# A change to a kernel

A Trainium2 kernel in Tile for eight cores. Each change is traced through the code before it is run; then its result is given, and at the end why.

## The inputs

From the reference program:

~~~python
D_MODEL = 1024
BATCH = 1
SEQ = 256
DEPTH = 1
DEC_BATCH = 1
DEC_SEQ = 1024
PAST_LEN = 128
GLA_HEADS = 4
GLA_DK = 64
GLA_DV = 128
GLA_QK_WIDTH = GLA_HEADS * GLA_DK
GLA_WIDTH = GLA_HEADS * GLA_DV
GLA_GATE_RANK = 16
GLA_GATE_TAU = 16.0
GLA_CHUNK = 64
RWKV_HEAD = 64
RWKV_WIDTH = D_MODEL - GLA_WIDTH
RWKV_HEADS = RWKV_WIDTH // RWKV_HEAD
RWKV_DECAY_RANK = 64
RWKV_AAA_RANK = 64
RWKV_GATE_RANK = 128
RWKV_GN_EPS = 64e-5
MIX_WIDTH = GLA_WIDTH + RWKV_WIDTH
GLA_SPLITS = (GLA_QK_WIDTH, GLA_QK_WIDTH, GLA_WIDTH, GLA_WIDTH, GLA_GATE_RANK, GLA_GATE_RANK)
RWKV_SPLITS = (RWKV_WIDTH, RWKV_WIDTH, RWKV_WIDTH, RWKV_DECAY_RANK, RWKV_DECAY_RANK, RWKV_AAA_RANK, RWKV_GATE_RANK)
GLA_COLS = sum(GLA_SPLITS)
RWKV_COLS = sum(RWKV_SPLITS)
IN_COLS = GLA_COLS + RWKV_COLS
D_FF = 2816
MEM_TOKENS = 256
MEM_HEADS = 4
MEM_HEAD_DIM = D_MODEL // MEM_HEADS
LN_EPS = 1e-5
DEEPNORM_ALPHA = (2.0 * DEPTH) ** 0.25
DEEPNORM_BETA = (8.0 * DEPTH) ** -0.25
~~~

The reference program's inputs, by name, type and shape, before any split over the cores:

~~~text
x_prompt: bfloat16 [1, 256, 1024]
x_sample: bfloat16 [1, 1024, 1024]
mem_prompt: bfloat16 [1, 256, 1024]
mem_sample: bfloat16 [1, 256, 1024]
ffn1_w_in: bfloat16 [1, 1024, 5632]
ffn1_w_out: bfloat16 [1, 2816, 1024]
ln_ffn1_g: bfloat16 [1, 1024]
ln_ffn1_b: bfloat16 [1, 1024]
mix_w_in: bfloat16 [1, 1024, 3424]
gla_gate_up_fwd: bfloat16 [1, 16, 256]
gla_gate_b_fwd: bfloat16 [1, 256]
gla_gate_up_bwd: bfloat16 [1, 16, 256]
gla_gate_b_bwd: bfloat16 [1, 256]
gla_norm_g: bfloat16 [1, 512]
rwkv_mu_prev: bfloat16 [1, 1856]
rwkv_mu_next: bfloat16 [1, 1856]
rwkv_w0_fwd: bfloat16 [1, 512]
rwkv_w_up_fwd: bfloat16 [1, 64, 512]
rwkv_w0_bwd: bfloat16 [1, 512]
rwkv_w_up_bwd: bfloat16 [1, 64, 512]
rwkv_a0: bfloat16 [1, 512]
rwkv_a_up: bfloat16 [1, 64, 512]
rwkv_g_up: bfloat16 [1, 128, 512]
rwkv_k_k: bfloat16 [1, 512]
rwkv_k_a: bfloat16 [1, 512]
rwkv_r_k: bfloat16 [1, 8, 64]
rwkv_lnx_g: bfloat16 [1, 512]
rwkv_lnx_b: bfloat16 [1, 512]
mix_w_out: bfloat16 [1, 1024, 1024]
ln_mix_g: bfloat16 [1, 1024]
ln_mix_b: bfloat16 [1, 1024]
mem_ln_g: bfloat16 [1, 1024]
mem_ln_b: bfloat16 [1, 1024]
ca_w_q: bfloat16 [1, 1024, 1024]
ca_w_kv: bfloat16 [1, 1024, 2048]
ca_w_o: bfloat16 [1, 1024, 1024]
ln_ca_g: bfloat16 [1, 1024]
ln_ca_b: bfloat16 [1, 1024]
ffn2_w_in: bfloat16 [1, 1024, 5632]
ffn2_w_out: bfloat16 [1, 2816, 1024]
ln_ffn2_g: bfloat16 [1, 1024]
ln_ffn2_b: bfloat16 [1, 1024]
~~~

## The kernel

This version passes the check below. Parts that the changes do not touch are left out, as marked.

~~~python
import math
import numpy as np
import ml_dtypes
from concourse import mybir
import concourse.bass as bass
from concourse.replica_groups import get_cc_xor_peer_info
ACT = mybir.ActivationFunctionType
ALU = mybir.AluOpType
BF = mybir.dt.bfloat16
F32 = mybir.dt.float32
HF = mybir.dt.float16
U16 = mybir.dt.uint16
P = 128
GROUPS = [list(range(8))]
ALPHA = 2.0 ** 0.25
NT = 164
NFF = 22
DECAY_SCALE = -math.exp(-0.5)
DUMP = None
def dump(name, ap):
    if DUMP is not None:
        DUMP(name, ap)
def input_shard_spec():
    return {}
def _consts():
    cols, parts, off = {}, [], 0
    def add(name, a):
        nonlocal off
        full = np.zeros((P, a.shape[1]), np.float32)
        full[: a.shape[0]] = a
        cols[name] = (off, a.shape[1])
        parts.append(full)
        off += a.shape[1]
    i = np.arange(P)
    r, c = i[:, None], i[None, :]
    add("ident", np.eye(P))
    add("ones1k", np.full((P, P), 1.0 / 1024))
    blk = (r // 64 == c // 64).astype(np.float32)
    add("blk64", blk)
# ... lines 40 to 46 left out
    strict = [(r < c).astype(np.float32), (r > c).astype(np.float32)]
    r3, c3 = np.arange(32)[:, None], np.arange(32)[None, :]
    incl3 = [(r3 <= c3) * 1.0, (r3 >= c3) * 1.0]
    strict3 = [(r3 < c3) * 1.0, (r3 > c3) * 1.0]
# ... lines 51 to 57 left out
    for l in range(7):
# ... lines 59 to 61 left out
        add(f"lv{l}_1", lo.T)
    return cols, np.concatenate(parts, 1).astype(ml_dtypes.bfloat16)
def kernel(tc, ins, outs):
    nc = tc.nc
    V, S, T, G = nc.vector, nc.scalar, nc.tensor, nc.gpsimd
    ccols, cdata = _consts()
    cdram = nc.inline_tensor(cdata, name="consts_tab")
    pm = np.ones((8, P, 2), np.float32)
    pm[0, :, 0] = 0
    pm[7, :, 1] = 0
    mdram = nc.inline_tensor(pm, name="edge_tab")
    pid = nc.sync.partition_id()
    pida = nc.scalar.partition_id()
    pidg = nc.gpsimd.partition_id()
    from contextlib import ExitStack
    es = ExitStack()
    with es:
        pool = es.enter_context(tc.sbuf_pool(name="main", bufs=1))
        wpool = es.enter_context(tc.sbuf_pool(name="wts", bufs=1))
        psp = es.enter_context(tc.psum_pool(name="ps", bufs=1))
        def ps(shape, dt=F32, tag="ps", bufs=8):
            return psp.tile(shape, dt, name="ps_" + tag, tag=tag, bufs=bufs)
        def sb(shape, dt, name, tag=None, bufs=1):
            return pool.tile(shape, dt, name=name, tag=tag or name, bufs=bufs)
        def wtile(shape, name):
            return wpool.tile(shape, BF, name=name, tag="w", bufs=5)
        def mm(out, lhsT, rhs, start=True, stop=True, **kw):
            T.matmul(out, lhsT, rhs, start=start, stop=stop, **kw)
        X, XP = ins["x_sample"][0], ins["x_prompt"][0]
        ct = sb([P, cdata.shape[1]], BF, "consts")
        nc.scalar.dma_start(out=ct[:, 0:P], in_=cdram[:, 0:P])
        xs = [sb([P, 1024], BF, f"xs{t}", tag=("sgS", "Tm")[t]) for t in range(2)]
        xp = [sb([36, 1024], BF, f"xp{t}", tag=("sgP", "TT")[t]) for t in range(2)]
        nc.sync.dma_start(out=xs[0][:], in_=X[bass.ds(pid * 128, 128), :])
        nc.sync.dma_start(out=xs[1][:], in_=X[bass.ds(((pid + 9 - 2 * (pid % 2)) % 8) * 128, 128), :])
        for t, (eng, q) in enumerate(((nc.scalar, pida), (nc.gpsimd, (pidg + 9 - 2 * (pidg % 2)) % 8))):
            eng.dma_start(out=xp[t][1:33, :], in_=XP[bass.ds(q * 32, 32), :])
            eng.dma_start(out=xp[t][0:1, :], in_=XP[bass.ds((q * 32 + 255) % 256, 1), :])
            eng.dma_start(out=xp[t][33:34, :], in_=XP[bass.ds((q * 32 + 32) % 256, 1), :])
            eng.dma_start(out=xp[t][34:35, :], in_=X[bass.ds((q * 128 + 1023) % 1024, 1), :])
            eng.dma_start(out=xp[t][35:36, :], in_=X[bass.ds((q * 128 + 128) % 1024, 1), :])
        nc.scalar.dma_start(out=ct[:, P:], in_=cdram[:, P:])
        def C(name):
            o, n = ccols[name]
            return ct[:, o : o + n]
        edge = sb([P, 2], F32, "edge")
        nc.scalar.dma_start(out=edge[:], in_=mdram[bass.ds(pida, 1), :, :].rearrange("o p c -> (o p) c"))
        def ffn_in_load(w, c):
            wt = wtile([P, 8, 2, 256], "win")
            for h in range(2):
                nc.sync.dma_start(
                    out=wt[:, :, h, :],
                    in_=w[:, h * 2816 + c * 256 : h * 2816 + (c + 1) * 256].rearrange("(k p) f -> p k f", p=P),
                )
            return wt
        ident = C("ident")
        identH = sb([P, P], HF, "identH")
        G.tensor_copy(identH[:], ident)
        va = sb([P, P], BF, "va")
        vb = sb([P, P], BF, "vb")
# ... lines 122 to 124 left out
        row = [0, 0]
        def vec(which, name, n=None):
            t = (va, vb)[which]
            ap = ins[name][tuple(slice(None) for _ in ins[name].shape)].flatten()
            n = n or ap.shape[0]
            k = n // P
            r0 = row[which]
            G.dma_start(out=t[r0 : r0 + k, :], in_=ap[0 : k * P].rearrange("(r c) -> r c", c=P))
            pcol[name] = (which, r0)
            row[which] += k
        for nme in ["ln_ffn1_g", "ln_ffn1_b", "mem_ln_g", "mem_ln_b", "ln_mix_g", "ln_mix_b", "ln_ca_g", "ln_ca_b",
                    "ln_ffn2_g", "ln_ffn2_b"]:
            vec(0, nme)
        for nme in ["rwkv_mu_prev", "rwkv_mu_next"]:
            ap = ins[nme][tuple(slice(None) for _ in ins[nme].shape)].flatten()
            r0 = row[1]
            G.dma_start(out=vb[r0 : r0 + 13, :], in_=ap[0:1664].rearrange("(r c) -> r c", c=P))
# ... lines 142 to 148 left out
        pvb = sb([P, P], F32, "pvb")
        def pv(name, k=0, n=1, rows=slice(0, P)):
            which, r0 = pcol[name]
            return (pva, pvb)[which][rows, r0 + k : r0 + k + n]
# ... lines 153 to 165 left out
        def ffn(w_in, w_out, xin, n, zout):
            hT = sb([P, NFF, NT], HF, "hT")
            for c in range(11):
                wt = ffn_in_load(w_in, c)
                pg = ps([P, 2, n])
                pu = ps([P, 2, n])
                for which, pp in ((0, pg), (1, pu)):
                    for j in range(2):
                        for k in range(8):
                            mm(pp[:, j, :], wt[:, k, which, j * P : (j + 1) * P], xin(k), k == 0, k == 7)
                sg = sb([P, 2, n], HF, "sg", bufs=2)
                S.activation(sg[:], pg[:], ACT.Silu)
                V.tensor_tensor(hT[:, 2 * c : 2 * c + 2, 0:n], sg[:], pu[:], ALU.mult)
            for c in range(4):
                po = ps([P, 2, n])
                wts = []
                for hh in range(2):
                    wt = wtile([P, 11, 256], "wout")
                    nc.sync.dma_start(out=wt[:], in_=w_out[hh * 1408 : hh * 1408 + 1408, c * 256 : c * 256 + 256].rearrange("(j p) f -> p j f", p=P))
                    wts.append(wt)
                for j2 in range(2):
                    for j in range(NFF):
                        mm(po[:, j2, :], wts[j // 11][:, j % 11, j2 * P : (j2 + 1) * P], hT[:, j, 0:n], j == 0, j == NFF - 1)
                if c == 0:
                    S.preload_act_table_set("natural_log_exp_and_others")
                zout(c, po)
        def layer_norm(z, n, g, b, out, eps):
            sq = sb([P, 8, NT], BF, "lnsq")
            for c in range(4):
                V.tensor_tensor(sq[:, 2 * c : 2 * c + 2, 0:n], z[:, 2 * c : 2 * c + 2, 0:n], z[:, 2 * c : 2 * c + 2, 0:n], ALU.mult)
            s1 = ps([P, n])
            s2 = ps([P, n])
            for k in range(8):
                mm(s1[:], C("ones1k"), z[:, k, 0:n], k == 0, k == 7)
            for k in range(8):
                mm(s2[:], C("ones1k"), sq[:, k, 0:n], k == 0, k == 7)
            mean = sb([P, NT], HF, "lnmean")
            msq = sb([P, NT], F32, "lnmsq")
            var = sb([P, NT], F32, "lnvar")
            rstd = sb([P, NT], HF, "lnrstd")
            V.tensor_copy(mean[:, 0:n], s1[:])
            S.activation(msq[:, 0:n], s1[:], ACT.Square)
            V.scalar_tensor_tensor(var[:, 0:n], s2[:], float(eps), msq[:, 0:n], ALU.add, ALU.subtract)
            V.tensor_scalar(var[:, 0:n], var[:, 0:n], float(eps), None, ALU.max)
            S.activation(var[:, 0:n], var[:, 0:n], ACT.Ln)
            S.activation(rstd[:, 0:n], var[:, 0:n], ACT.Exp, scale=-0.5)
            tt = sb([P, 8, NT], HF, "lnt", tag="lnsq")
            for c in range(4):
                sl = slice(2 * c, 2 * c + 2)
                V.tensor_tensor(tt[:, sl, 0:n], z[:, sl, 0:n], mean[:, 0:n].unsqueeze(1).broadcast_to([P, 2, n]), ALU.subtract)
                V.tensor_tensor(tt[:, sl, 0:n], tt[:, sl, 0:n], rstd[:, 0:n].unsqueeze(1).broadcast_to([P, 2, n]), ALU.mult)
                for k in range(2 * c, 2 * c + 2):
                    V.tensor_scalar(out(k), tt[:, k, 0:n], pv(g, k), pv(b, k), ALU.mult, ALU.add)
        mT = sb([P, 8, 512], HF, "mT", tag="sc")
        wkv = sb([P, 8, 256], BF, "wkv", tag="bkbd")
        kvmine = sb([P, 1024], HF, "kvmine", tag="Ps")
        memt = [sb([P, 1024], BF, f"memt{i}", tag=("Tm", "TT", "Xb", "Bt")[i]) for i in range(4)]
        def mem_load():
            for s4 in range(4):
                src = (ins["mem_prompt"], ins["mem_sample"])[s4 // 2][0]
                nc.sync.dma_start(out=memt[s4][:], in_=src[(s4 % 2) * P : (s4 % 2 + 1) * P, :])
            for hh in range(2):
                nc.sync.dma_start(
                    out=wkv[:, :, hh * P : (hh + 1) * P],
                    in_=ins["ca_w_kv"][0][:, bass.ds(hh * 1024 + pid * P, P)].rearrange("(k p) f -> p k f", p=P),
                )
        def params():
            for t, o in ((va, pva), (vb, pvb)):
                pt = ps([P, P], BF)
                T.transpose(pt[:], t[:], ident)
                V.tensor_copy(o[:], pt[:])
        mud = []
        def mu_diag():
            mp0, mn0 = pcol["rwkv_mu_prev"][1], pcol["rwkv_mu_next"][1]
            cmu = sb([P, 15], F32, "cmu")
            V.tensor_tensor(cmu[:], pvb[:, mp0 : mp0 + 15], pvb[:, mn0 : mn0 + 15], ALU.add)
            V.tensor_scalar(cmu[:], cmu[:], -1.0, 1.0, ALU.mult, ALU.add)
            for j, (t, o) in enumerate(((pvb, mp0), (cmu, 0), (pvb, mn0))):
                dg = sb([P, 15, P], HF, f"diag{j}", tag=("Xb", "WU", "Bt")[j])
                for i in range(15):
                    V.tensor_scalar(dg[:, i, :], identH[:], t[:, o + i : o + i + 1], None, ALU.mult)
                mud.append(dg)
        mag = sb([P, 4, 2], F32, "memag")
        def mem_stats(s4):
            st = sb([P, 2, 6], F32, "memst", bufs=2)
            for hh in range(2):
                V.bn_stats(st[:, hh, :], memt[s4][:, hh * 512 : (hh + 1) * 512])
            V.bn_aggr(mag[:, s4, :], st[:])
        def mem_rstd():
            V.tensor_scalar(mag[:, :, 1], mag[:, :, 1], 1e-5, None, ALU.add)
            S.activation(mag[:, :, 1], mag[:, :, 1], ACT.Ln)
            S.activation(mag[:, :, 1], mag[:, :, 1], ACT.Exp, scale=-0.5)
        def mem_trans(s4):
            mn = sb([P, 1024], HF, "memn", tag=("WU", "bk")[s4 % 2])
            V.tensor_scalar(mn[:], memt[s4][:], mag[:, s4, 0:1], mag[:, s4, 1:2], ALU.subtract, ALU.mult)
            pt = ps([P, 8, P], HF)
            for k in range(8):
                T.transpose(pt[:, k, :], mn[:, k * P : (k + 1) * P], identH[:])
            for k in range(8):
                V.tensor_scalar(mT[:, k, s4 * P : (s4 + 1) * P], pt[:, k, :], pv("mem_ln_g", k), pv("mem_ln_b", k), ALU.mult, ALU.add)
        def mem_kv():
            pk = ps([P, 512])
            for k in range(8):
                mm(pk[:], wkv[:, k, 0:P], mT[:, k, :], k == 0, k == 7)
            S.copy(kvmine[:, 0:512], pk[:])
            pk = ps([P, 4, P])
            for t4 in range(4):
                for k in range(8):
                    mm(pk[:, t4, :], mT[:, k, t4 * P : (t4 + 1) * P], wkv[:, k, P : 2 * P], k == 0, k == 7)
            S.copy(kvmine[:, 512:1024], pk[:].rearrange("p a b -> p (a b)"))
        par = pid % 2
        z1 = sb([P, 8, NT], HF, "z")
        zsend = sb([P, 8, NT], HF, "zsend", tag="bt")
        zrecv = sb([P, 8, NT], HF, "zrecv", tag="kt")
        hT1 = sb([P, 11, 2, NT], HF, "hT1", tag="hT")
        w_in, w_out = ins["ffn1_w_in"][0], ins["ffn1_w_out"][0]
        for c in range(6):
            nj = 2 if c < 5 else 1
            wt = wtile([P, 8, 2, 256], "win")
            for h in range(2):
                nc.sync.dma_start(
                    out=wt[:, :, h, 0 : nj * P],
                    in_=w_in[:, bass.ds(par * 1408 + (h * 2816 + c * 256), nj * P)].rearrange("(k p) f -> p k f", p=P),
                )
            if c == 2:
                mem_load()
            if c == 4:
                params()
            for j in range(nj):
                pg = ps([P, 2, NT])
                pu = ps([P, 2, NT])
                for which, pp in ((0, pg), (1, pu)):
                    for k in range(8):
                        mm(pp[:], wt[:, k, which, j * P : (j + 1) * P], xT[:, k, :, :], k == 0, k == 7)
                sg = sb([P, 2, NT], HF, "sg", bufs=2)
                S.activation(sg[:], pg[:], ACT.Silu)
                V.tensor_tensor(hT1[:, 2 * c + j, :, :], sg[:], pu[:], ALU.mult)
        S.preload_act_table_set("natural_log_exp_and_others")
        for s4 in range(4):
            mem_stats(s4)
        mem_rstd()
        for c in range(4):
            wt = wtile([P, 11, 256], "wout")
            nc.sync.dma_start(out=wt[:], in_=w_out[bass.ds(par * 1408, 1408), c * 256 : c * 256 + 256].rearrange("(j p) f -> p j f", p=P))
            for j2 in range(2):
                po = ps([P, 2, NT])
                for j in range(11):
                    mm(po[:], wt[:, j, j2 * P : (j2 + 1) * P], hT1[:, j, :, :], j == 0, j == 10)
                m = 2 * c + j2
                S.copy(zsend[:, m, :], po[:, 1, :])
                V.scalar_tensor_tensor(z1[:, m, :], po[:, 0, :], 0.5 / ALPHA, xT[:, m, 0, :], ALU.mult, ALU.add)
            if c:
                mem_trans(c - 1)
        with tc.collective(replica_groups=GROUPS, shared_outs=[zrecv[:]], sems=4, alternate_barrier_sems=True) as cc:
            for arm in tc.SwitchCoreId([mybir.EngineType.Pool], n=128):
                peer = get_cc_xor_peer_info(arm.logical, 1, node_id_4=arm.node_id_4)
                for c in range(4):
                    cs = slice(2 * c, 2 * c + 2)
                    cc.remote_dma(zrecv[:, cs, :], zsend[:, cs, :], remote_sem=cc.sems[c], pid=peer.peer_pid,
                                  routing_id=peer.peer_routing_id, dma_engine_mask=peer.peer_dma_mask)
            for c in range(4):
                cc.wait_inc(cc.sems[c], 16, acquire=[zrecv[:, 2 * c : 2 * c + 2, :]])
        mem_trans(3)
        mem_kv()
        for c in range(4):
            cs = slice(2 * c, 2 * c + 2)
            V.scalar_tensor_tensor(z1[:, cs, :], zrecv[:, cs, :], 0.5 / ALPHA, z1[:, cs, :], ALU.mult, ALU.add)
        x1T = sb([P, 8, NT], HF, "x1T")
        layer_norm(z1, NT, "ln_ffn1_g", "ln_ffn1_b", lambda k: x1T[:, k, :], 1e-5 / ALPHA ** 2)
        mu_diag()
        for col, e in ((0, 0), (130, 0), (129, 1), (163, 1)):
            V.tensor_scalar(x1T[:, :, col], x1T[:, :, col], edge[:, e : e + 1], None, ALU.mult)
        dump("x1T", x1T[:])
        def broadcast(dst, src, sems_name, **kw):
            with tc.collective(replica_groups=GROUPS, shared_outs=[dst], sems=1) as cc:
                (recv,) = cc.sems
                inc = cc.remote_dma_broadcast_einops(dst, src, remote_sem=recv, **kw)
                cc.wait_inc(recv, inc, acquire=[dst])
        mw = ins["mix_w_in"][0]
        def wload(src, c0, n):
            wt = wtile([P, 8, 512], "wmix")
            nc.sync.dma_start(out=wt[:, :, 0:n], in_=src[:, c0 : c0 + n].rearrange("(k p) f -> p k f", p=P))
            return wt
        wup = sb([P, 2, 512], BF, "wup")
        G.memset(wup[:], 0.0)
        G.dma_start(out=wup[0:64, 0, :], in_=ins["rwkv_w_up_fwd"][0])
        G.dma_start(out=wup[64:128, 1, :], in_=ins["rwkv_w_up_bwd"][0])
        w0 = sb([P, 2, 512], BF, "w0")
        G.memset(w0[:], 0.0)
        G.dma_start(out=w0[0:1, 0, :], in_=ins["rwkv_w0_fwd"][:, :])
        G.dma_start(out=w0[0:1, 1, :], in_=ins["rwkv_w0_bwd"][:, :])
        gup = sb([32, 2, 256], BF, "gup")
        G.memset(gup[:], 0.0)
        G.dma_start(out=gup[0:16, 0, :], in_=ins["gla_gate_up_fwd"][0])
        G.dma_start(out=gup[16:32, 1, :], in_=ins["gla_gate_up_bwd"][0])
        gb0 = sb([32, 2, 256], BF, "gb0")
        G.memset(gb0[:], 0.0)
        G.dma_start(out=gb0[0:1, 0, :], in_=ins["gla_gate_b_fwd"][:, :])
        G.dma_start(out=gb0[0:1, 1, :], in_=ins["gla_gate_b_bwd"][:, :])
        aup = sb([64, 512], BF, "aup")
        G.dma_start(out=aup[:], in_=ins["rwkv_a_up"][0])
        gateup = sb([P, 512], BF, "gateup")
        G.dma_start(out=gateup[:], in_=ins["rwkv_g_up"][0])
        def proj(pp, wt, c0, m):
            for k in range(8):
                mm(pp, wt[:, k, c0 : c0 + m], x1T[:, k, :], k == 0, k == 7)
        def shift(wt, c0, idx, m, n, out, out_p):
            pp = ps([m, n, NT])
            for j in range(n):
                proj(pp[:, j, :], wt, c0 + j * P, m)
            psb = sb([P, 2, NT], HF, "sh_p", bufs=3)
            S.copy(psb[0:m, 0:n, :], pp[:])
            pq = ps([m, n, 162])
            for j in range(n):
                for o in range(3):
                    mm(pq[:, j, :], mud[o][0:m, idx + j, 0:m], psb[0:m, j, o : o + 162], o == 0, o == 2)
            V.tensor_copy(out, pq[:, :, 0:128])
            V.tensor_copy(out_p, pq[:, :, 130:162])
        def shift1(wt, c0, idx, m, t):
            shift(wt, c0, idx, m, 1, t[:, 0:128].unsqueeze(1), t[:, 128:160].unsqueeze(1))
        S.preload_act_table_set("sigmoid_and_others")
        wt = wtile([P, 8, 512], "wmix")
        nc.sync.dma_start(out=wt[:, :, 0:32], in_=mw[:, 1536:1568].rearrange("(k p) f -> p k f", p=P))
        nc.sync.dma_start(out=wt[:, :, 32:352], in_=mw[:, 3104:3424].rearrange("(k p) f -> p k f", p=P))
        wdT = sb([P, 160], HF, "wdT")
        shift1(wt, 32, 12, P, wdT)
        adT = sb([64, 160], HF, "adT")
        shift1(wt, 160, 13, 64, adT)
        gdT = sb([P, 160], HF, "gdT")
        shift1(wt, 224, 14, P, gdT)
        ggT = sb([32, 160], HF, "ggT")
        pp = ps([32, NT])
        proj(pp[:], wt, 0, 32)
        S.copy(ggT[:, 0:128], pp[:, 1:129])
        S.copy(ggT[:, 128:160], pp[:, 131:163])
        S.activation(wdT[:], wdT[:], ACT.Tanh)
        S.activation(gdT[:], gdT[:], ACT.Sigmoid)
        sgS = sb([P, 2, 512], HF, "sgS")
        sgP = sb([P, 2, 512], HF, "sgP")
        G.memset(sgP[:], 0.0)
        for d in range(2):
            pp = ps([P, 512])
            mm(pp[:], wdT[:, 0:128], wup[:, d, :], True, False)
            mm(pp[:], C("row0"), w0[:, d, :], False, True)
            S.activation(sgS[:, d, :], pp[:], ACT.Sigmoid)
            pp = ps([32, 512])
            mm(pp[:], wdT[:, 128:160], wup[:, d, :], True, False)
            mm(pp[:], C("row0")[:, 0:32], w0[:, d, :], False, True)
            S.activation(sgP[0:32, d, :], pp[:], ACT.Sigmoid)
        aT = sb([P, 4, 160], HF, "aT")
        for i in range(4):
            pp = ps([P, 160])
            mm(pp[:], aup[:, i * P : (i + 1) * P], adT[:])
            S.activation(aT[:, i, :], pp[:], ACT.Sigmoid, bias=pv("rwkv_a0", i))
        gateT = sb([P, 4, 160], HF, "gateT")
        for i in range(4):
            pp = ps([P, 160])
            mm(pp[:], gateup[:, i * P : (i + 1) * P], gdT[:])
            V.tensor_copy(gateT[:, i, :], pp[:])
        def rw_block(c0, idx0, name):
            o = sb([P, 4, 160], HF, name)
            wt = wload(mw, 1568 + c0, 512)
            for i in (0, 2):
                shift(wt, i * P, idx0 + i, P, 2, o[:, i : i + 2, 0:128], o[:, i : i + 2, 128:160])
            return o
        ggn = sb([P, 4, 160], HF, "ggn")
        wt = wload(mw, 1024, 512)
        for i in range(4):
            pp = ps([P, NT])
            proj(pp[:], wt, i * P, P)
            sgm = sb([P, NT], HF, "sgm", bufs=2)
            S.activation(sgm[:], pp[:], ACT.Sigmoid)
            V.scalar_tensor_tensor(ggn[:, i, 0:128], pp[:, 1:129], pv("gla_norm_g", i), sgm[:, 1:129], ALU.mult, ALU.mult)
            V.scalar_tensor_tensor(ggn[:, i, 128:160], pp[:, 131:163], pv("gla_norm_g", i), sgm[:, 131:163], ALU.mult, ALU.mult)
        S.preload_act_table_set("natural_log_exp_and_others")
        laS = sb([P, 2, 256], HF, "laS")
        laP = sb([P, 2, 256], HF, "laP")
        G.memset(laP[:], 0.0)
        for src_, n, out_ in ((ggT[:, 0:128], 128, laS), (ggT[:, 128:160], 32, laP)):
            pp = ps([n, 2, 256])
            for d in range(2):
                mm(pp[:, d, :], src_, gup[:, d, :], True, False)
                mm(pp[:, d, :], C("row0")[0:32, 0:n], gb0[:, d, :], False, True)
            ab = sb([P, 2, 256], F32, "la_ab", bufs=2)
            S.activation(ab[0:n], pp[:], ACT.Abs)
            S.activation(ab[0:n], ab[0:n], ACT.Exp, scale=-1.0)
            S.activation(ab[0:n], ab[0:n], ACT.Ln, bias=1.0)
            V.scalar_tensor_tensor(out_[0:n], pp[:], 0.0, ab[0:n], ALU.min, ALU.subtract)
        krT = rw_block(512, 4, "krT")
        rT = rw_block(0, 0, "rT")
        kkT = sb([P, 4, 160], HF, "kkT")
        kq = sb([P, 4, 160], BF, "kq")
        for i in range(4):
            V.tensor_scalar(kkT[:, i, :], krT[:, i, :], pv("rwkv_k_k", i), None, ALU.mult)
        V.tensor_tensor(kq[:], kkT[:], kkT[:], ALU.mult)
        rn = sb([P, 4, 160], F32, "rn")
        for i in range(0, 4, 2):
            pp = ps([P, 2, 160])
            mm(pp[:], C("blk64"), kq[:, i : i + 2, :])
            V.tensor_scalar(rn[:, i : i + 2, :], pp[:], 1e-24, None, ALU.max)
        rnb = sb([P, 4, 160], F32, "rnb")
        S.activation(rn[:], rn[:], ACT.Ln, scale=2.0 ** 30)
        lnb = sb([P, 1], F32, "lnb")
        V.memset(lnb[:], 15.0 * math.log(2.0))
        S.activation(rnb[:], rn[:], ACT.Exp, scale=-0.5, bias=lnb[:])
        V.tensor_tensor(kkT[:], kkT[:], rnb[:], ALU.mult)
        k2T = sb([P, 4, 160], HF, "k2T")
        for i in range(4):
            ka1 = sb([P, 1], F32, "ka1", bufs=4)
            V.tensor_scalar(ka1[:], pv("rwkv_k_a", i), -1.0, 1.0, ALU.mult, ALU.add)
            V.tensor_scalar(k2T[:, i, :], aT[:, i, :], pv("rwkv_k_a", i), ka1[:], ALU.mult, ALU.add)
        V.tensor_tensor(k2T[:], k2T[:], krT[:], ALU.mult)
        nbT = sb([P, 4, 160], HF, "nbT")
        V.tensor_scalar(nbT[:], aT[:], -1.0, None, ALU.mult)
        V.tensor_tensor(nbT[:], nbT[:], kkT[:], ALU.mult)
        ar = sb([P, 2, 4, 2, 160], BF, "ar")
        bt = sb([P, 2, 4, 160], BF, "bt")
        kt = sb([P, 2, 4, 160], BF, "kt")
        rho = sb([P, 2, 4, 2], BF, "rho")
        for d in range(2):
            for i in range(4):
                pp = ps([P, 322])
                for which, (sg_, tri, o, n) in enumerate(((sgS, C(f"tri{d}"), 0, 128), (sgP, C(f"trip{d}"), 128, 32))):
                    l = sg_[:, d, i * P : (i + 1) * P]
                    mm(pp[:, o : o + n], l, tri[:, 0:n])
                    mm(pp[:, 160 + o : 160 + o + n], l, tri[:, n : 2 * n])
                    mm(pp[:, 320 + which : 321 + which], l, C("half")[:, 0:1])
                E = sb([P, 322], BF, "E", bufs=2)
                E2 = sb([P, 160], BF, "E2", bufs=2)
                S.activation(E[:], pp[:], ACT.Exp, scale=DECAY_SCALE)
                S.activation(E2[:], pp[:, 0:160], ACT.Exp, scale=-DECAY_SCALE)
                V.tensor_tensor(ar[:, d, i, 1, :], rT[:, i, :], E[:, 0:160], ALU.mult)
                V.tensor_tensor(ar[:, d, i, 0, :], kkT[:, i, :], E[:, 160:320], ALU.mult)
                V.tensor_tensor(bt[:, d, i, :], nbT[:, i, :], E2[:], ALU.mult)
                V.tensor_tensor(kt[:, d, i, :], k2T[:, i, :], E2[:], ALU.mult)
                V.tensor_copy(rho[:, d, i, :], E[:, 320:322])
        vT = rw_block(1024, 8, "vT")
        bon = sb([P, 4, 160], HF, "bon")
        V.tensor_tensor(kq[:], rT[:], k2T[:], ALU.mult)
        for i in range(4):
            V.tensor_scalar(bon[:, i, :], kq[:, i, :], pv("rwkv_r_k", i), None, ALU.mult)
        bonv = sb([P, 4, 160], HF, "bonv")
        for i in range(0, 4, 2):
            pp = ps([P, 2, 160])
            mm(pp[:], C("blk64"), bon[:, i : i + 2, :])
            V.tensor_tensor(bonv[:, i : i + 2, :], pp[:], vT[:, i : i + 2, :], ALU.mult)
        def plain_block(c0, name, scales):
            o = sb([P, 4, 160], HF, name)
            wt = wload(mw, c0, 512)
            for i in (0, 2):
                pp = ps([P, 2, NT])
                for j in range(2):
                    proj(pp[:, j, :], wt, (i + j) * P, P)
                S.mul(o[:, i : i + 2, 0:128], pp[:, :, 1:129], scales[i // 2])
                S.mul(o[:, i : i + 2, 128:160], pp[:, :, 131:163], scales[i // 2])
            return o
        qkT = plain_block(0, "qkT", (0.125, 1.0))
        vgT = plain_block(512, "vgT", (1.0, 1.0))
        sc = sb([P, 20, 4, P], HF, "sc")
        Tm = sb([P, 20, P], HF, "Tm")
        TT = sb([P, 20, P], HF, "TT")
        G.tensor_copy(Tm[:], ident.unsqueeze(1).broadcast_to([P, 20, P]))
        G.tensor_copy(TT[:], ident.unsqueeze(1).broadcast_to([P, 20, P]))
        def lvmask(l, d, n):
            return C(f"lv{l}_{d}").bitcast(U16).unsqueeze(1).broadcast_to([P, n, P])
        def half(ap, l, par):
            return ap.rearrange("p u (b q m) -> p u b q m", q=2, m=1 << l)[:, :, :, par, :]
        def lvh(l, d, par, n):
            v = C(f"lv{l}_{d}").bitcast(U16).rearrange("p (b q m) -> p b q m", q=2, m=1 << l)[:, :, par, :]
            return v.unsqueeze(1).broadcast_to([P, n, 64 >> l, 1 << l])
        def evac_scores(u, d, pp):
            dst = sc[:, u, :, :].rearrange("p a b -> p (a b)")
            V.copy_predicated(half(TT[:, u : u + 1, :], 0, 1 - d), lvh(0, 1 - d, 1 - d, 1), half(pp[:, 0:P].unsqueeze(1), 0, 1 - d))
            if u % 2 == 0:
                V.tensor_tensor(dst, pp[:], C(f"smask{d}"), ALU.mult)
            else:
                raw = sb([P, 512], F32, "scr", tag="la_ab", bufs=2)
                S.copy(raw[:], pp[:])
                G.tensor_tensor(dst, raw[:], C(f"smask{d}"), ALU.mult)
        for d in range(2):
            for h in range(8):
                i, hp = h // 2, h % 2
                hs = slice(hp * 64, hp * 64 + 64)
                pp = ps([P, 512])
                pv4 = pp[:].rearrange("p (x y c) -> p x y c", x=2, y=2)
# ... lines 551 to 553 left out
            for hp in range(2):
                hs = slice(hp * 64, hp * 64 + 64)
                pp = ps([P, 512])
                pv4 = pp[:].rearrange("p (x y c) -> p x y c", x=2, y=2)
                mm(pp[:], C("zeros")[hs, :], C("smask0")[hs, :], True, True)
                for i in range(4):
                    qs = slice(i * 32, i * 32 + 32)
                    mm(pv4[qs, :, 0, qs], bt[hs, d, i, 128:160], ar[hs, d, i, :, 128:160], False, True, skip_group_check=True, tile_position=(hp * 64, i * 32))
                    mm(pv4[qs, :, 1, qs], kt[hs, d, i, 128:160], ar[hs, d, i, :, 128:160], False, True, skip_group_check=True, tile_position=(hp * 64, i * 32))
                evac_scores(16 + d * 2 + hp, d, pp)
        Bt = sb([P, 20, P], BF, "Bt")
        bk = sb([P, 2, 16, 64], BF, "bk")
        vtok = sb([P, 8, 64], HF, "vtok")
        vpu = sb([P, 2, 64], HF, "vpu")
        bkbd = sb([P, 2, 4, 4, 64], BF, "bkbd")
# ... lines 569 to 579 left out
        pt = ps([P, 4, P], HF)
# ... lines 581 to 583 left out
        pt = ps([P, 6, P], BF)
# ... lines 585 to 598 left out
        def vunit(u):
            return vtok[:, u % 8, :] if u < 16 else vpu[:, u % 2, :]
# ... lines 601 to 611 left out
        for d in range(2):
            for i in range(2):
# ... lines 614 to 618 left out
                E = sb([P, 162], BF, "Eg", bufs=2)
# ... lines 620 to 647 left out
        pt = ps([P, 4, P], BF)
# ... lines 649 to 659 left out
        pt = ps([64, 2, P], BF)
# ... lines 661 to 671 left out
        Xb = sb([P, 20, P], HF, "Xb")
# ... lines 673 to 676 left out
            def tview(t):
                return t[:].rearrange("p u (b m) -> p u b m", m=1 << l)
# ... lines 679 to 710 left out
        WU = sb([P, 20, P], BF, "WU")
# ... lines 712 to 716 left out
        FS = 388
# ... lines 718 to 763 left out
        QT = sb([P, 8, 160], BF, "QT", tag="Bt")
# ... lines 765 to 774 left out
        pp = ps([P, 2, 4, 32])
# ... lines 776 to 823 left out
        py = ps([P, 4, P])
# ... lines 825 to 847 left out
        pop = ps([P, 4, 32])
# ... lines 849 to 898 left out
        def square_proj(w, src, evac):
            for c in range(2):
                wt = wload(w, c * 512, 512)
                for j2 in range(2):
                    pp = ps([P, 2, 160])
                    for j in range(2):
                        for k in range(8):
                            mm(pp[:, j, :], wt[:, k, (j2 * 2 + j) * P : (j2 * 2 + j + 1) * P], src[:, k, :], k == 0, k == 7)
                    evac(c * 4 + j2 * 2, pp)
        z2 = sb([P, 8, NT], HF, "z")
        def z_mix(k0, pp):
            V.scalar_tensor_tensor(z2[:, k0 : k0 + 2, 0:128], pp[:, :, 0:128], 1.0 / ALPHA, x1T[:, k0 : k0 + 2, 1:129], ALU.mult, ALU.add)
            V.scalar_tensor_tensor(z2[:, k0 : k0 + 2, 128:160], pp[:, :, 128:160], 1.0 / ALPHA, x1T[:, k0 : k0 + 2, 131:163], ALU.mult, ALU.add)
# ... lines 912 to 943 left out
        PT = sb([P, 4, 2, 160], HF, "PT", tag="ar")
# ... lines 945 to 949 left out
        pt = ps([P, 2, P], HF)
# ... lines 951 to 965 left out
        def z_ca(k0, pp):
            V.scalar_tensor_tensor(z3[:, k0 : k0 + 2, 0:160], pp[:], 1.0 / ALPHA, x2T[:, k0 : k0 + 2, :], ALU.mult, ALU.add)
# ... lines 968 to 972 left out
        def z_ffn2(c, po):
            V.scalar_tensor_tensor(z4[:, 2 * c : 2 * c + 2, 0:160], po[:], 0.5 / ALPHA, x3T[:, 2 * c : 2 * c + 2, :], ALU.mult, ALU.add)
# ... lines 975 to 979 left out
        pt = ps([P, 8, P], HF)
# ... lines 981 to 983 left out
        pt = ps([32, 8, P], HF)
# ... lines 985 to 988 left out
        yph = [wpool.tile([32, 4, 1024], BF, name=f"ypa{i}", tag="w", bufs=5) for i in range(2)]
# ... lines 990 to 1011 left out
~~~

## The check

Each version is built for the chip and then run in the instruction-level simulator with its race detector on. The run must end, and the outputs must be finite and agree with the reference within bounds. A version can fail by a data race, a semaphore race, a deadlock, NaN or inf, wrong values, a read of memory that it has not written, or a refusal by the build. The simulator fills memory that was never written with NaN and refuses most reads of bytes that still belong to an earlier tile. Tile gives a tile its slot at its first write; tiles of one tag take their slots in the order in which the code first writes them, while other ready work may be reordered; a deadlock over slots is found when the kernel is built.

## Change 1, to the kernel above

~~~diff
--- before.py
+++ after.py
@@ -72,7 +72,6 @@
     mdram = nc.inline_tensor(pm, name="edge_tab")
     pid = nc.sync.partition_id()
     pida = nc.scalar.partition_id()
-    pidg = nc.gpsimd.partition_id()
     from contextlib import ExitStack
     es = ExitStack()
     with es:
@@ -94,13 +93,12 @@
         xp = [sb([36, 1024], BF, f"xp{t}", tag=("sgP", "TT")[t]) for t in range(2)]
         nc.sync.dma_start(out=xs[0][:], in_=X[bass.ds(pid * 128, 128), :])
         nc.sync.dma_start(out=xs[1][:], in_=X[bass.ds(((pid + 9 - 2 * (pid % 2)) % 8) * 128, 128), :])
-        for t, (eng, q) in enumerate(((nc.scalar, pida), (nc.gpsimd, (pidg + 9 - 2 * (pidg % 2)) % 8))):
+        for t, (eng, q) in enumerate(((nc.scalar, pida), (nc.sync, (pid + 9 - 2 * (pid % 2)) % 8))):
             eng.dma_start(out=xp[t][1:33, :], in_=XP[bass.ds(q * 32, 32), :])
             eng.dma_start(out=xp[t][0:1, :], in_=XP[bass.ds((q * 32 + 255) % 256, 1), :])
             eng.dma_start(out=xp[t][33:34, :], in_=XP[bass.ds((q * 32 + 32) % 256, 1), :])
             eng.dma_start(out=xp[t][34:35, :], in_=X[bass.ds((q * 128 + 1023) % 1024, 1), :])
             eng.dma_start(out=xp[t][35:36, :], in_=X[bass.ds((q * 128 + 128) % 1024, 1), :])
-        nc.scalar.dma_start(out=ct[:, P:], in_=cdram[:, P:])
         def C(name):
             o, n = ccols[name]
             return ct[:, o : o + n]
@@ -191,36 +189,45 @@
                 zout(c, po)
         def layer_norm(z, n, g, b, out, eps):
             sq = sb([P, 8, NT], BF, "lnsq")
-            for c in range(4):
-                V.tensor_tensor(sq[:, 2 * c : 2 * c + 2, 0:n], z[:, 2 * c : 2 * c + 2, 0:n], z[:, 2 * c : 2 * c + 2, 0:n], ALU.mult)
             s1 = ps([P, n])
             s2 = ps([P, n])
-            for k in range(8):
-                mm(s1[:], C("ones1k"), z[:, k, 0:n], k == 0, k == 7)
+            for c in range(4):
+                sl = slice(2 * c, 2 * c + 2)
+                V.tensor_tensor(sq[:, sl, 0:n], z[:, sl, 0:n], z[:, sl, 0:n], ALU.mult)
+                for k in range(2 * c, 2 * c + 2):
+                    mm(s1[:], C("ones1k"), z[:, k, 0:n], k == 0, k == 7)
             for k in range(8):
                 mm(s2[:], C("ones1k"), sq[:, k, 0:n], k == 0, k == 7)
             mean = sb([P, NT], HF, "lnmean")
             msq = sb([P, NT], F32, "lnmsq")
             var = sb([P, NT], F32, "lnvar")
             rstd = sb([P, NT], HF, "lnrstd")
+            S.activation(msq[:, 0:n], s1[:], ACT.Square)
             V.tensor_copy(mean[:, 0:n], s1[:])
-            S.activation(msq[:, 0:n], s1[:], ACT.Square)
             V.scalar_tensor_tensor(var[:, 0:n], s2[:], float(eps), msq[:, 0:n], ALU.add, ALU.subtract)
             V.tensor_scalar(var[:, 0:n], var[:, 0:n], float(eps), None, ALU.max)
             S.activation(var[:, 0:n], var[:, 0:n], ACT.Ln)
             S.activation(rstd[:, 0:n], var[:, 0:n], ACT.Exp, scale=-0.5)
             tt = sb([P, 8, NT], HF, "lnt", tag="lnsq")
+            for c in range(2):
+                sl = slice(4 * c, 4 * c + 4)
+                V.tensor_tensor(tt[:, sl, 0:n], z[:, sl, 0:n], mean[:, 0:n].unsqueeze(1).broadcast_to([P, 4, n]), ALU.subtract)
             for c in range(4):
                 sl = slice(2 * c, 2 * c + 2)
-                V.tensor_tensor(tt[:, sl, 0:n], z[:, sl, 0:n], mean[:, 0:n].unsqueeze(1).broadcast_to([P, 2, n]), ALU.subtract)
                 V.tensor_tensor(tt[:, sl, 0:n], tt[:, sl, 0:n], rstd[:, 0:n].unsqueeze(1).broadcast_to([P, 2, n]), ALU.mult)
                 for k in range(2 * c, 2 * c + 2):
-                    V.tensor_scalar(out(k), tt[:, k, 0:n], pv(g, k), pv(b, k), ALU.mult, ALU.add)
-        mT = sb([P, 8, 512], HF, "mT", tag="sc")
+                    if k % 2:
+                        S.activation(out(k), tt[:, k, 0:n], ACT.Identity, scale=pv(g, k), bias=pv(b, k))
+                    else:
+                        V.tensor_scalar(out(k), tt[:, k, 0:n], pv(g, k), pv(b, k), ALU.mult, ALU.add)
+        early = sb([P, 10240], HF, "early", tag="sc")
+        mT = early[:, 0:4096].rearrange("p (k t) -> p k t", k=8)
+        mud = [early[:, 4096 + j * 1920 : 4096 + (j + 1) * 1920].rearrange("p (i c) -> p i c", i=15) for j in range(3)]
         wkv = sb([P, 8, 256], BF, "wkv", tag="bkbd")
         kvmine = sb([P, 1024], HF, "kvmine", tag="Ps")
         memt = [sb([P, 1024], BF, f"memt{i}", tag=("Tm", "TT", "Xb", "Bt")[i]) for i in range(4)]
         def mem_load():
+            nc.sync.dma_start(out=ct[:, P:], in_=cdram[:, P:])
             for s4 in range(4):
                 src = (ins["mem_prompt"], ins["mem_sample"])[s4 // 2][0]
                 nc.sync.dma_start(out=memt[s4][:], in_=src[(s4 % 2) * P : (s4 % 2 + 1) * P, :])
@@ -234,17 +241,15 @@
                 pt = ps([P, P], BF)
                 T.transpose(pt[:], t[:], ident)
                 V.tensor_copy(o[:], pt[:])
-        mud = []
         def mu_diag():
             mp0, mn0 = pcol["rwkv_mu_prev"][1], pcol["rwkv_mu_next"][1]
             cmu = sb([P, 15], F32, "cmu")
             V.tensor_tensor(cmu[:], pvb[:, mp0 : mp0 + 15], pvb[:, mn0 : mn0 + 15], ALU.add)
             V.tensor_scalar(cmu[:], cmu[:], -1.0, 1.0, ALU.mult, ALU.add)
             for j, (t, o) in enumerate(((pvb, mp0), (cmu, 0), (pvb, mn0))):
-                dg = sb([P, 15, P], HF, f"diag{j}", tag=("Xb", "WU", "Bt")[j])
+                dg = mud[j]
                 for i in range(15):
-                    V.tensor_scalar(dg[:, i, :], identH[:], t[:, o + i : o + i + 1], None, ALU.mult)
-                mud.append(dg)
+                    G.tensor_scalar(dg[:, i, :], identH[:], t[:, o + i : o + i + 1], None, ALU.mult)
         mag = sb([P, 4, 2], F32, "memag")
         def mem_stats(s4):
             st = sb([P, 2, 6], F32, "memst", bufs=2)
@@ -262,7 +267,11 @@
             for k in range(8):
                 T.transpose(pt[:, k, :], mn[:, k * P : (k + 1) * P], identH[:])
             for k in range(8):
-                V.tensor_scalar(mT[:, k, s4 * P : (s4 + 1) * P], pt[:, k, :], pv("mem_ln_g", k), pv("mem_ln_b", k), ALU.mult, ALU.add)
+                o = mT[:, k, s4 * P : (s4 + 1) * P]
+                if k % 2:
+                    S.activation(o, pt[:, k, :], ACT.Identity, scale=pv("mem_ln_g", k), bias=pv("mem_ln_b", k))
+                else:
+                    V.tensor_scalar(o, pt[:, k, :], pv("mem_ln_g", k), pv("mem_ln_b", k), ALU.mult, ALU.add)
         def mem_kv():
             pk = ps([P, 512])
             for k in range(8):
@@ -287,9 +296,16 @@
                     out=wt[:, :, h, 0 : nj * P],
                     in_=w_in[:, bass.ds(par * 1408 + (h * 2816 + c * 256), nj * P)].rearrange("(k p) f -> p k f", p=P),
                 )
-            if c == 2:
+            if c == 3:
+                for s4 in range(4):
+                    mem_stats(s4)
+                S.preload_act_table_set("natural_log_exp_and_others")
+                mem_rstd()
+                mu_diag()
+            if c == 5:
+                mem_trans(0)
+            if c == 1:
                 mem_load()
-            if c == 4:
                 params()
             for j in range(nj):
                 pg = ps([P, 2, NT])
@@ -301,9 +317,6 @@
                 S.activation(sg[:], pg[:], ACT.Silu)
                 V.tensor_tensor(hT1[:, 2 * c + j, :, :], sg[:], pu[:], ALU.mult)
         S.preload_act_table_set("natural_log_exp_and_others")
-        for s4 in range(4):
-            mem_stats(s4)
-        mem_rstd()
         for c in range(4):
             wt = wtile([P, 11, 256], "wout")
             nc.sync.dma_start(out=wt[:], in_=w_out[bass.ds(par * 1408, 1408), c * 256 : c * 256 + 256].rearrange("(j p) f -> p j f", p=P))
@@ -314,8 +327,8 @@
                 m = 2 * c + j2
                 S.copy(zsend[:, m, :], po[:, 1, :])
                 V.scalar_tensor_tensor(z1[:, m, :], po[:, 0, :], 0.5 / ALPHA, xT[:, m, 0, :], ALU.mult, ALU.add)
-            if c:
-                mem_trans(c - 1)
+            if c < 3:
+                mem_trans(c + 1)
         with tc.collective(replica_groups=GROUPS, shared_outs=[zrecv[:]], sems=4, alternate_barrier_sems=True) as cc:
             for arm in tc.SwitchCoreId([mybir.EngineType.Pool], n=128):
                 peer = get_cc_xor_peer_info(arm.logical, 1, node_id_4=arm.node_id_4)
@@ -325,17 +338,15 @@
                                   routing_id=peer.peer_routing_id, dma_engine_mask=peer.peer_dma_mask)
             for c in range(4):
                 cc.wait_inc(cc.sems[c], 16, acquire=[zrecv[:, 2 * c : 2 * c + 2, :]])
-        mem_trans(3)
-        mem_kv()
         for c in range(4):
             cs = slice(2 * c, 2 * c + 2)
             V.scalar_tensor_tensor(z1[:, cs, :], zrecv[:, cs, :], 0.5 / ALPHA, z1[:, cs, :], ALU.mult, ALU.add)
         x1T = sb([P, 8, NT], HF, "x1T")
         layer_norm(z1, NT, "ln_ffn1_g", "ln_ffn1_b", lambda k: x1T[:, k, :], 1e-5 / ALPHA ** 2)
-        mu_diag()
         for col, e in ((0, 0), (130, 0), (129, 1), (163, 1)):
             V.tensor_scalar(x1T[:, :, col], x1T[:, :, col], edge[:, e : e + 1], None, ALU.mult)
         dump("x1T", x1T[:])
+        mem_kv()
         def broadcast(dst, src, sems_name, **kw):
             with tc.collective(replica_groups=GROUPS, shared_outs=[dst], sems=1) as cc:
                 (recv,) = cc.sems
@@ -369,37 +380,54 @@
         def proj(pp, wt, c0, m):
             for k in range(8):
                 mm(pp, wt[:, k, c0 : c0 + m], x1T[:, k, :], k == 0, k == 7)
-        def shift(wt, c0, idx, m, n, out, out_p):
+        pending = []
+        def flush(keep=0):
+            while len(pending) > keep:
+                pending.pop(0)()
+        def shift(wt, c0, idx, m, n, out, out_p, then=None):
             pp = ps([m, n, NT])
             for j in range(n):
                 proj(pp[:, j, :], wt, c0 + j * P, m)
             psb = sb([P, 2, NT], HF, "sh_p", bufs=3)
             S.copy(psb[0:m, 0:n, :], pp[:])
-            pq = ps([m, n, 162])
-            for j in range(n):
-                for o in range(3):
-                    mm(pq[:, j, :], mud[o][0:m, idx + j, 0:m], psb[0:m, j, o : o + 162], o == 0, o == 2)
-            V.tensor_copy(out, pq[:, :, 0:128])
-            V.tensor_copy(out_p, pq[:, :, 130:162])
-        def shift1(wt, c0, idx, m, t):
-            shift(wt, c0, idx, m, 1, t[:, 0:128].unsqueeze(1), t[:, 128:160].unsqueeze(1))
+            def rest():
+                pq = ps([m, n, 162])
+                for j in range(n):
+                    for o in range(3):
+                        mm(pq[:, j, :], mud[o][0:m, idx + j, 0:m], psb[0:m, j, o : o + 162], o == 0, o == 2)
+                V.tensor_copy(out, pq[:, :, 0:128])
+                V.tensor_copy(out_p, pq[:, :, 130:162])
+                if then is not None:
+                    then()
+            flush()
+            pending.append(rest)
+        def shift1(wt, c0, idx, m, t, then=None):
+            shift(wt, c0, idx, m, 1, t[:, 0:128].unsqueeze(1), t[:, 128:160].unsqueeze(1), then)
         S.preload_act_table_set("sigmoid_and_others")
         wt = wtile([P, 8, 512], "wmix")
         nc.sync.dma_start(out=wt[:, :, 0:32], in_=mw[:, 1536:1568].rearrange("(k p) f -> p k f", p=P))
         nc.sync.dma_start(out=wt[:, :, 32:352], in_=mw[:, 3104:3424].rearrange("(k p) f -> p k f", p=P))
         wdT = sb([P, 160], HF, "wdT")
-        shift1(wt, 32, 12, P, wdT)
         adT = sb([64, 160], HF, "adT")
+        gdT = sb([P, 160], HF, "gdT")
+        ggT = sb([32, 160], HF, "ggT")
+        shift1(wt, 32, 12, P, wdT, lambda: S.activation(wdT[:], wdT[:], ACT.Tanh))
         shift1(wt, 160, 13, 64, adT)
-        gdT = sb([P, 160], HF, "gdT")
-        shift1(wt, 224, 14, P, gdT)
-        ggT = sb([32, 160], HF, "ggT")
+        shift1(wt, 224, 14, P, gdT, lambda: S.activation(gdT[:], gdT[:], ACT.Sigmoid))
         pp = ps([32, NT])
         proj(pp[:], wt, 0, 32)
         S.copy(ggT[:, 0:128], pp[:, 1:129])
         S.copy(ggT[:, 128:160], pp[:, 131:163])
-        S.activation(wdT[:], wdT[:], ACT.Tanh)
-        S.activation(gdT[:], gdT[:], ACT.Sigmoid)
+        ggn = sb([P, 4, 160], HF, "ggn")
+        wt = wload(mw, 1024, 512)
+        for i in range(4):
+            pp = ps([P, NT])
+            proj(pp[:], wt, i * P, P)
+            flush()
+            sgm = sb([P, NT], HF, "sgm", bufs=2)
+            S.activation(sgm[:], pp[:], ACT.Sigmoid)
+            V.scalar_tensor_tensor(ggn[:, i, 0:128], pp[:, 1:129], pv("gla_norm_g", i), sgm[:, 1:129], ALU.mult, ALU.mult)
+            V.scalar_tensor_tensor(ggn[:, i, 128:160], pp[:, 131:163], pv("gla_norm_g", i), sgm[:, 131:163], ALU.mult, ALU.mult)
         sgS = sb([P, 2, 512], HF, "sgS")
         sgP = sb([P, 2, 512], HF, "sgP")
         G.memset(sgP[:], 0.0)
@@ -428,15 +456,6 @@
             for i in (0, 2):
                 shift(wt, i * P, idx0 + i, P, 2, o[:, i : i + 2, 0:128], o[:, i : i + 2, 128:160])
             return o
-        ggn = sb([P, 4, 160], HF, "ggn")
-        wt = wload(mw, 1024, 512)
-        for i in range(4):
-            pp = ps([P, NT])
-            proj(pp[:], wt, i * P, P)
-            sgm = sb([P, NT], HF, "sgm", bufs=2)
-            S.activation(sgm[:], pp[:], ACT.Sigmoid)
-            V.scalar_tensor_tensor(ggn[:, i, 0:128], pp[:, 1:129], pv("gla_norm_g", i), sgm[:, 1:129], ALU.mult, ALU.mult)
-            V.scalar_tensor_tensor(ggn[:, i, 128:160], pp[:, 131:163], pv("gla_norm_g", i), sgm[:, 131:163], ALU.mult, ALU.mult)
         S.preload_act_table_set("natural_log_exp_and_others")
         laS = sb([P, 2, 256], HF, "laS")
         laP = sb([P, 2, 256], HF, "laP")
@@ -478,6 +497,18 @@
         nbT = sb([P, 4, 160], HF, "nbT")
         V.tensor_scalar(nbT[:], aT[:], -1.0, None, ALU.mult)
         V.tensor_tensor(nbT[:], nbT[:], kkT[:], ALU.mult)
+        def plain_block(c0, name, scales):
+            o = sb([P, 4, 160], HF, name)
+            wt = wload(mw, c0, 512)
+            for i in (0, 2):
+                pp = ps([P, 2, NT])
+                for j in range(2):
+                    proj(pp[:, j, :], wt, (i + j) * P, P)
+                flush()
+                S.mul(o[:, i : i + 2, 0:128], pp[:, :, 1:129], scales[i // 2])
+                S.mul(o[:, i : i + 2, 128:160], pp[:, :, 131:163], scales[i // 2])
+            return o
+        vT = rw_block(1024, 8, "vT")
         ar = sb([P, 2, 4, 2, 160], BF, "ar")
         bt = sb([P, 2, 4, 160], BF, "bt")
         kt = sb([P, 2, 4, 160], BF, "kt")
@@ -499,7 +530,7 @@
                 V.tensor_tensor(bt[:, d, i, :], nbT[:, i, :], E2[:], ALU.mult)
                 V.tensor_tensor(kt[:, d, i, :], k2T[:, i, :], E2[:], ALU.mult)
                 V.tensor_copy(rho[:, d, i, :], E[:, 320:322])
-        vT = rw_block(1024, 8, "vT")
+        qkT = plain_block(0, "qkT", (0.125, 1.0))
         bon = sb([P, 4, 160], HF, "bon")
         V.tensor_tensor(kq[:], rT[:], k2T[:], ALU.mult)
         for i in range(4):
@@ -509,17 +540,6 @@
             pp = ps([P, 2, 160])
             mm(pp[:], C("blk64"), bon[:, i : i + 2, :])
             V.tensor_tensor(bonv[:, i : i + 2, :], pp[:], vT[:, i : i + 2, :], ALU.mult)
-        def plain_block(c0, name, scales):
-            o = sb([P, 4, 160], HF, name)
-            wt = wload(mw, c0, 512)
-            for i in (0, 2):
-                pp = ps([P, 2, NT])
-                for j in range(2):
-                    proj(pp[:, j, :], wt, (i + j) * P, P)
-                S.mul(o[:, i : i + 2, 0:128], pp[:, :, 1:129], scales[i // 2])
-                S.mul(o[:, i : i + 2, 128:160], pp[:, :, 131:163], scales[i // 2])
-            return o
-        qkT = plain_block(0, "qkT", (0.125, 1.0))
         vgT = plain_block(512, "vgT", (1.0, 1.0))
         sc = sb([P, 20, 4, P], HF, "sc")
         Tm = sb([P, 20, P], HF, "Tm")
~~~

### Trace

1. The hunks in order.
- `pidg` goes; the five `xp[1]` loads move from gpsimd to sync, using `pid`. `ct[:, P:]` moves from the scalar queue at the start to sync inside `mem_load`.
- `layer_norm`: squares are interleaved with the `s1` matmuls; the subtraction works in halves of four; odd `k` of the last step goes to ScalarE as Identity.
- `early` (tag `sc`) holds `mT` and three `mud` views; the `diag` tiles (tags `Xb`, `WU`, `Bt`) go. `mu_diag` multiplies on GpSimd.
- `mem_trans`: odd `k` on ScalarE.
- FFN loop: `mem_load` and `params` at c=1; statistics, `mem_rstd`, `mu_diag` at c=3; `mem_trans(0)` at c=5; `mem_trans(c + 1)` for c<3 in the output loop. `mem_kv` moves behind the edge scaling.
- `shift` defers its second half through `pending`/`flush`; `ggn`, `plain_block`, `vT`, `qkT` move.

2. Is `pidg` read anywhere else? The printed lines read it only in the replaced tuple. Lines left out cannot be checked. The new `q` is `(pid + 9 - 2*(pid%2)) % 8`: pid 0 gives 1, pid 1 gives 0, pid 7 gives 14%8=6, which is the xor peer and the same formula as `xs[1]`. Rows 1..32, 0, 33, 34 and 35 of `xp[1]` are all still loaded. The engine issuing the loads and the engine holding the register agree (both sync).

3. Who reads `ct[:, P:]` before the new load? `C("ident")` is columns 0..127, loaded by `ct[:, 0:P]`. Before c=1 the printed readers are `identH` from `ident`; `params` at c=1 follows `mem_load` and uses only `ident`. `ones1k` is first read in `layer_norm`, after the FFN. FFN matmuls read `wt` and `xT`. Lines 153 to 165, where `xT` is made, are not printed, so a use of another constant there cannot be excluded. On printed lines every reader follows the writer, and the order is a tracked dependency on `ct`.

4. Slots of the moved loads. `memt[0]` and `memt[1]` take `Tm` and `TT` from `xs[1]` and `xp[1]`. Could the sync queue wait on work that it feeds itself? Their release needs the transposes of `xs` and `xp`, whose loads stand earlier on sync. Weight loads for c=0 and c=1 are also ahead. No later sync DMA is needed for that release, so there is no cycle. `memt[2]`, `memt[3]` take `Xb`, `Bt`, and `wkv` takes `bkbd`, as they did one trip later.

5. `early` bounds: `mT` is elements 0..4095 (8×512). `mud[j]` starts at 4096, 6016, 7936, and the last ends at 9856, below 10240. Bytes: 10240×2 = 20480, and `sc` is 20·4·128·2 = 20480, so the tag does not grow. Elements 9856 onward are neither written nor read. The largest diagonal index is 14 (`idx` 14, n=1), within 15. For rT, kT, vT the indices reach 3, 7, 11.

6. Does anything in `early` outlive `sc`'s first write? Readers are `mem_kv` and each `rest`. The last `rest` is `vT`, i=2; it is flushed in `plain_block(0, "qkT", ...)` at i=0. `sc` is first written in `evac_scores`, later. All readers of `early` are traced before that write, so its release needs nothing behind `sc`.

7. Is `mud` written before read? `mu_diag` at c=3 needs `pvb`, written by `params` at c=1, and `identH`. Both precede it. Columns `mp0..mp0+14` are the same as before. `cmu` comes from VectorE; Tile supplies the wait to GpSimd. Operands are all in SBUF: `identH` HF, output HF, an F32 [P,1] scalar. GpSimd is barred from PSUM and none is here. Each core reads and writes its own partitions, so the cross-core staleness that the Trainium skill describes for consecutive Pool instructions does not arise with `identH`.

8. Memory statistics. At c=3 `mem_stats(0..3)` reads `memt`, loaded at c=1. `mem_rstd` runs Ln and Exp, then Silu returns for c=3..5 with no printed preload. Could Silu hit the wrong table? The Trainium skill page "ScalarE: Activation LUTs" says that a missing function writes wrong results without a fault, but also that a back-end pass puts a load before each activation needing one. That costs time, not values; a preload is not the only loader.

9. `mem_trans` trips: 0 at c=5, then output loop c=0→1, c=1→2, c=2→3; c=3 none. Four in all, `memn` alternating `WU`, `bk`, `WU`, `bk` in code order. `mem_kv` afterwards reads all of `mT[:, k, 0:512]`, complete. `pt` is 8×128×2 = 2048 bytes, one bank, now read by VectorE and ScalarE. The skill's PSUM page forbids two engines on one bank and quadrant together, reads included. Tile's bank tracker serialises same-bank pairs of a tensor, so the collision is closed. PSUM reads of HF are allowed; outputs go to SBUF.

10. ScalarE Identity: `scale*in + bias` with pointer scale and bias equals the multiply then add. The [P,1] F32 pointers `pv(g, k)`, `pv(b, k)` are a form that the engine takes. Identity is among the fillers present in every set.

11. `layer_norm` accumulation: c=0 issues k=0,1 with start at k=0; c=3 issues k=6,7 with stop at 7. `s1` and `s2` are separate tiles, hence separate banks; only one group is open in each. `s2` starts after all squares are written. Subtraction: c=0 covers 0..3, c=1 covers 4..7, with a [P,4,n] broadcast; multiplication then runs by pairs. `tt` takes the `lnsq` slot after the `s2` matmuls read `sq`, and those do not depend on `tt`. No element is missed.

12. The queue `pending`, by hand. `shift1` wdT: flush empty, append. adT: flush runs wdT's rest and Tanh. gdT: runs adT's rest. `ggn` i=0: runs gdT's rest and Sigmoid. Then `sgS` reads `wdT`, `aT` reads `adT`, `gateT` reads `gdT`: all written.
krT: i=0 appended; i=2 flushes it. rT i=0 flushes krT's second half; rT i=2 flushes rT's first. Of krT and rT, `kkT` and `k2T` read krT only: complete. vT i=0 flushes rT's second half, before `ar` reads `rT`. vT's second half is flushed in `qkT`, before `bonv` reads `vT`. No further shift is printed, so nothing is left pending.

13. Closures: `rest` captures `psb`, `m`, `n`, `out`, `idx` of its own call, not the rebound `wt` or `pp`. `sh_p` has three buffers and at most two are live. `pp` is released after `S.copy`, so deferral holds no PSUM. Each `pq` is first written at flush, after the next `pp`, in code order; eight slots suffice.

14. The collective: its sends, `sems` and waits are untouched. Moving `mem_trans(3)` and `mem_kv` removes no wait on `zrecv`; the `z1` adds still follow `acquire`. `mem_kv` writes `kvmine` before its later use, the printed broadcast helper being defined after it.

15. Weighing: no fault follows from the printed lines. The riskiest new access is `vT`'s last deferred read of `mud` in the slot that `sc` inherits, together with `rT`'s second half before `ar`; `flush()` in `shift` and in `plain_block` closes both. What remains is the late load of `ct[:, P:]` against unprinted lines 153 to 165. The forecast is that the version passes.

Verdict before the run: it passes the check (chance of passing: 83 in 100).

### Result

The version passed the check.

## Why change 1 passed

A near version deadlocked:

~~~text
concourse.bass_interp.DeadlockException: Deadlock detected!
Tile kvall_2300 (needed by I-2302, InstRemoteDMABroadcastHostgenTriggerAnt from kernel.py::351) is waiting for a slot of tag 'hT' of pool 'main' (bufs=1); all of that tag's slots are held by hT1_214.
Tile diag0_389 (needed by I-390, InstTensorScalarPtr from kernel.py::251) is waiting for a slot of tag 'Xb' of pool 'main' (bufs=1); all of that tag's slots are held by memt2_208.
Tile diag2_421 (needed by I-422, InstTensorScalarPtr from kernel.py::251) is waiting for a slot of tag 'Bt' of pool 'main' (bufs=1); all of that tag's slots are held by memt3_209.
[cut]
~~~

From that version to this one:

~~~diff
--- before.py
+++ after.py
@@ -221,5 +221,7 @@
                     else:
                         V.tensor_scalar(out(k), tt[:, k, 0:n], pv(g, k), pv(b, k), ALU.mult, ALU.add)
-        mT = sb([P, 8, 512], HF, "mT", tag="sc")
+        early = sb([P, 10240], HF, "early", tag="sc")
+        mT = early[:, 0:4096].rearrange("p (k t) -> p k t", k=8)
+        mud = [early[:, 4096 + j * 1920 : 4096 + (j + 1) * 1920].rearrange("p (i c) -> p i c", i=15) for j in range(3)]
         wkv = sb([P, 8, 256], BF, "wkv", tag="bkbd")
         kvmine = sb([P, 1024], HF, "kvmine", tag="Ps")
@@ -240,5 +242,4 @@
                 T.transpose(pt[:], t[:], ident)
                 V.tensor_copy(o[:], pt[:])
-        mud = []
         def mu_diag():
             mp0, mn0 = pcol["rwkv_mu_prev"][1], pcol["rwkv_mu_next"][1]
@@ -247,8 +248,7 @@
             V.tensor_scalar(cmu[:], cmu[:], -1.0, 1.0, ALU.mult, ALU.add)
             for j, (t, o) in enumerate(((pvb, mp0), (cmu, 0), (pvb, mn0))):
-                dg = sb([P, 15, P], HF, f"diag{j}", tag=("Xb", "WU", "Bt")[j])
+                dg = mud[j]
                 for i in range(15):
                     G.tensor_scalar(dg[:, i, :], identH[:], t[:, o + i : o + i + 1], None, ALU.mult)
-                mud.append(dg)
         mag = sb([P, 4, 2], F32, "memag")
         def mem_stats(s4):
~~~

The fragile place is the early `mu_diag()` at `if c == 3:`. In the near version `dg = sb([P, 15, P], HF, f"diag{j}", tag=("Xb", "WU", "Bt")[j])` asks there for slots that the memory tiles still hold: the message says diag0_389 waits for `Xb`, held by memt2_208, and diag2_421 for `Bt`, held by memt3_209. Their last readers are `mem_trans(2)` and `mem_trans(3)`, in the output loop.

The likely closing link, which the cut message does not show, is `WU`. `mem_trans` puts `memn` 0 and 2 there, behind diag1, which the code writes first. diag1 is freed only after the `shift` matmuls, which need diag0 too. So diag0 waits for memt2, memt2 for `memn` 2, and that for diag1 and diag0. The kvall wait on hT1 looks like a consequence.

The rule, from the checker's statement, is that a tile takes its slot at first write, in code order within a tag. Here `dg = mud[j]` writes into `early`, tag `sc`, whose next owner, `sc`, is first written in `evac_scores`, after the last `rest`. In the starting kernel the same tags were safe because `mu_diag()` stood after all four `mem_trans` calls.

On a chip. No chip run of this version is shown, and a pass in the simulator leaves that open.

The trace in hindsight. The forecast was right. Steps 5 and 6 decided it: `mT` and the three diagonals end at element 9856 of 10240, 20480 bytes, the size of `sc`, and every reader of `early` precedes `sc`. The trace did not ask what that move prevents. Step 7 checks `mu_diag` at c=3 for data only, and step 9 follows `memn` through `WU` without noting that diag1 used that tag; the cycle with memt2 and memt3 stays unnamed. Step 15 puts the main risk later, at `vT`.

Steps 2 and 3 rested partly on left-out lines; the result settles both doubts, a further reader of `pidg` and a reader of `ct[:, P:]` ahead of its load.

To carry over. When a block that allocates tiles is moved earlier, list for each of its tags the tile then holding the slot and that tile's last reader, and check that this reader needs no slot that the moved block takes.
